# A change to a kernel

A Trainium2 kernel in Tile. Each change is traced through the code before it is run; then its result is given, and at the end why.

## The inputs

From the reference program:

~~~python
D_MODEL = 1024
BATCH = 1
SEQ = 512
DEPTH = 2
CHUNK = 64
Q_BLOCK = 128
NORM_EPS = 1e-6
CONV_K = 4
D_FF = 2816
N_MEM = 256
SSD_HEADS = 8
SSD_HEAD_DIM = 64
SSD_WIDTH = SSD_HEADS * SSD_HEAD_DIM
SSD_GROUPS = 2
SSD_STATE = 64
SSD_CONV_DIM = SSD_WIDTH + 2 * SSD_GROUPS * SSD_STATE
SSD_IN = SSD_WIDTH + SSD_CONV_DIM + SSD_HEADS
MLA_HEADS = 4
MLA_Q_LORA = 256
MLA_KV_LORA = 128
MLA_NOPE = 64
MLA_ROPE = 32
MLA_V = 64
MLA_WIDTH = MLA_HEADS * MLA_V
MLA_IN = MLA_Q_LORA + MLA_KV_LORA + MLA_ROPE
ROPE_THETA = 10000.0
GDN_HEADS = 4
GDN_DK = 64
GDN_DV = 64
GDN_QK_WIDTH = GDN_HEADS * GDN_DK
GDN_WIDTH = GDN_HEADS * GDN_DV
GDN_CONV_DIM = 2 * GDN_QK_WIDTH + GDN_WIDTH
GDN_IN = GDN_CONV_DIM + GDN_WIDTH + 2 * GDN_HEADS
D_MIX = SSD_WIDTH + MLA_WIDTH + GDN_WIDTH
IN_COLS = SSD_IN + MLA_IN + GDN_IN
XA_HEADS = 4
XA_HEAD_DIM = D_MODEL // XA_HEADS
N_NORMS = 9
FFN1_PRE = 0
FFN1_POST = 1
MIX_PRE = 2
MIX_POST = 3
MEM_NORM = 4
XA_PRE = 5
XA_POST = 6
FFN2_PRE = 7
~~~

The reference program's inputs, by name, type and shape:

~~~text
x: float32 [1, 512, 1024]
mem: float32 [1, 256, 1024]
positions: int32 [1, 512]
norm_g: float32 [2, 9, 1024]
ffn_w_up: float32 [2, 2, 1024, 5632]
ffn_w_down: float32 [2, 2, 2816, 1024]
w_in: float32 [2, 1024, 2736]
ssd_conv_w: float32 [2, 4, 768]
ssd_conv_b: float32 [2, 768]
ssd_dt_bias: float32 [2, 8]
ssd_a_log: float32 [2, 8]
ssd_d: float32 [2, 8]
ssd_norm_g: float32 [2, 512]
mla_q_norm_g: float32 [2, 256]
mla_w_uq: float32 [2, 256, 384]
mla_kv_norm_g: float32 [2, 128]
mla_w_ukv: float32 [2, 128, 512]
gdn_conv_w: float32 [2, 4, 768]
gdn_dt_bias: float32 [2, 4]
gdn_a_log: float32 [2, 4]
gdn_norm_g: float32 [2, 64]
w_out: float32 [2, 1024, 1024]
xa_w_q: float32 [2, 1024, 1024]
xa_w_kv: float32 [2, 1024, 2048]
xa_w_o: float32 [2, 1024, 1024]
~~~

## The kernel

This version passes the check below. Parts that the changes do not touch are left out, as marked.

~~~python
from contextlib import ExitStack
import numpy as np
import concourse.bass as bass
import concourse.tile as tile
from concourse import mybir
from concourse._compat import with_exitstack
F32 = mybir.dt.float32
F32R = mybir.dt.float32r
I32 = mybir.dt.int32
AF = mybir.ActivationFunctionType
ALU = mybir.AluOpType
AX = mybir.AxisListType
PSUM = bass.MemoryType.PSUM
P = 128
D = 1024
S = 512
NT = S // P
KD = D // P
FF = 2816
NF = FF // P
NM = 256
EPS = 1e-6
C_Z = 0
C_XBC = 512
C_DT = 1280
C_MLA = 1288
C_GDN = 1704
C_GZ = 2472
XA_SCALE = 256 ** -0.5
MLA_SCALE = 96 ** -0.5
NEG = -1.0e30
def bc(ap, axis, n):
    a = ap.unsqueeze(axis)
    shape = list(a.shape)
    shape[axis] = n
    return a.to_broadcast(shape)
def flat(ap):
    return ap.rearrange("p a b -> p (a b)")
def hf(ap, f):
    return ap.rearrange("p (j f) n -> p f j n", f=2)[:, f]
OUT_ORDER = [6, 7, 0, 1, 2, 3, 4, 5]
LAG = 80.0
class Clock:
    def __init__(self):
        self.t = dict.fromkeys("TVSG", 0.0)
        self.stream = None
    def op(self, e, cost):
        s = self.stream
        if s is None:
            self.t[e] += cost
            return
        start = self.t[e] if s.last == e else max(self.t[e], s.t + LAG)
        self.t[e] = start + cost
        s.t, s.last = max(s.t, start + cost), e
def free_size(ap):
    n = 1
    for d in ap.shape[1:]:
        n *= d
    return n
class Engine:
    def __init__(self, clock, key, eng):
        self.clock, self.key, self.eng = clock, key, eng
        self.table = None
    def __getattr__(self, name):
        f = getattr(self.eng, name)
        def call(*args, **kw):
            self.clock.op(self.key, self.cost(name, args, kw))
            return f(*args, **kw)
        return call
    def cost(self, name, args, kw):
        out = kw["out"] if "out" in kw else args[0]
        n = free_size(out)
        if self.key == "T":
            if name == "transpose":
                return 107.0
            m, k = free_size(args[1]), free_size(args[2])
            return max(0.83 * m, 0.417 * k) if args[1].dtype == F32R else 1.667 * max(m, k)
        if self.key == "V":
            src = kw.get("in_", kw.get("in0", args[1] if len(args) > 1 else None))
            n = max(n, free_size(src)) if hasattr(src, "shape") else n
            fast = name in ("tensor_copy", "tensor_scalar")
            return 75.0 + n * (0.55 if fast else 1.04)
        if self.key == "S":
            load = kw["func"] in (AF.Exp, AF.Silu) and kw["func"] != self.table
            if load:
                self.table = kw["func"]
            return 190.0 + 1280.0 * load + 0.83 * n + (93.0 if kw.get("accum_out") is not None else 0.0)
        if name == "dma_start":
            return 100.0
        if kw.get("op") == ALU.pow:
            return 300.0 + 165.0 * n
        return 180.0 + n * (2.1 if name == "tensor_tensor" else 1.1)
class Event:
    def __init__(self):
        self.t = None
class Stream:
    def __init__(self, gen, prio):
        self.gen, self.prio = gen, prio
        self.t, self.last, self.next = 0.0, None, "T"
        self.wait = None
        self.done = Event()
class Trunk:
    def __init__(self, ctx, tc, a):
        self.tc, self.nc, self.a = tc, tc.nc, a
        self.last = {}
        self.clock = Clock()
        self.T, self.V, self.SC, self.G = (Engine(self.clock, k, e) for k, e in (
            ("T", self.nc.tensor), ("V", self.nc.vector), ("S", self.nc.scalar), ("G", self.nc.gpsimd)))
        E = ctx.enter_context
        self.const = E(tc.tile_pool(name="const", bufs=1))
        self.main = E(tc.tile_pool(name="main", bufs=1))
        self.wp = E(tc.tile_pool(name="wp", bufs=1))
        self.gp = E(tc.tile_pool(name="gp", bufs=2))
        self.tmp = E(tc.tile_pool(name="tmp", bufs=1))
        self.st = E(tc.tile_pool(name="st", bufs=4))
        self.cur = E(tc.tile_pool(name="pa", bufs=4, space=PSUM))
        self.alt = E(tc.tile_pool(name="pb", bufs=4, space=PSUM))
        self.dr = E(tc.tile_pool(name="dr", bufs=1, space=bass.MemoryType.DRAM))
        self.h = [self.main.tile([P, D], F32, name=f"h{t}") for t in range(NT)]
        self.xhi = self.main.tile([P, KD, S], F32R, name="xhi")
        self.xlo = self.main.tile([P, KD, S], F32R, name="xlo")
    def sel(self, out, in_, pattern, base, mult, op):
        self.nc.gpsimd.affine_select(out=out, in_=in_, pattern=pattern, base=base,
                                     channel_multiplier=mult, compare_op=op, fill=0.0)
    def setup_early(self):
        nc, c = self.nc, self.const
        self.ones = c.tile([P, P], F32, name="ones")
        nc.gpsimd.memset(self.ones, 1.0)
        self.ident = c.tile([P, P], F32, name="ident")
        self.sel(self.ident, self.ones, [[-1, P]], 0, 1, ALU.is_equal)
        self.mhalf = c.tile([P, 1], F32, name="mhalf")
        nc.gpsimd.memset(self.mhalf, -0.5)
    def setup(self):
        nc, c = self.nc, self.const
        ones = self.ones
        self.tri = c.tile([P, P], F32, name="tri")
        self.sel(self.tri, ones, [[1, P]], 0, -1, ALU.is_ge)
        self.strict_r = c.tile([P, P], F32R, name="strict_r")
        self.sel(self.strict_r, ones, [[-1, P]], 0, 1, ALU.is_gt)
        self.strict = self.strict_r.bitcast(F32)
        m = c.tile([P, 8, 16], F32, name="bmask")
# ... lines 142 to 145 left out
        m = c.tile([P, 8, 16], F32, name="nmask")
# ... lines 147 to 150 left out
        for w in (16, 32):
            nb = P // (2 * w)
            m = c.tile([P, P], F32, name=f"off{w}")
# ... lines 154 to 161 left out
    def params(self):
        nc, c, a = self.nc, self.const, self.a
        L = 2
        rows = c.tile([P, P], F32, name="prow")
        r = 0
        self.pcol = {}
        def put(key, ap):
            nonlocal r
            n = ap.shape[0]
            nc.gpsimd.dma_start(out=rows[r:r + n, :], in_=ap)
            self.pcol[key] = r
            r += n
        for l in range(L):
# ... lines 175 to 179 left out
        self.pc = c.tile([P, r], F32, name="pc")
# ... lines 181 to 183 left out
        def bcast(*parts):
            t = c.tile([P, L, sum(n for _, n in parts)], F32, name="b_" + parts[0][0])
            o = 0
            for name, n in parts:
                nc.gpsimd.dma_start(out=t[:, :, o:o + n], in_=bc(a[name], 0, P))
                o += n
            return t
# ... lines 191 to 195 left out
        nc.vector.tensor_scalar(out=self.nega, in0=self.nega, scalar1=-1.0, scalar2=None, op0=ALU.mult)
    def pcv(self, key, l, j):
        k = self.pcol[(key, l)] + j
        return self.pc[:, k:k + 1]
    def rope(self):
        nc, c = self.nc, self.const
        with self.tc.tile_pool(name="rp", bufs=1) as rp:
            posi = rp.tile([P, NT], I32, name="posi")
            nc.gpsimd.dma_start(out=posi, in_=self.a["positions"].rearrange("b (t p) -> p (b t)", p=P))
            pos = rp.tile([P, NT], F32, name="pos")
            nc.vector.tensor_copy(pos, posi)
            inv = (np.float32(1.0) / (np.float32(10000.0) ** (np.arange(0, 32, 2, dtype=np.float32) / np.float32(32)))).astype(np.float32)
            ang = rp.tile([P, NT, 16], F32, name="ang")
            for j in range(16):
                nc.vector.tensor_scalar(out=ang[:, :, j], in0=pos, scalar1=float(inv[j]), scalar2=None, op0=ALU.mult)
            MAGIC = 1.5 * 2.0 ** 23
            k = rp.tile([P, NT, 16], F32, name="kk")
            kh = rp.tile([P, NT, 16], F32, name="kh")
# ... lines 214 to 226 left out
            PI = float(np.float32(np.pi))
            PI = PI if PI <= np.pi else float(np.nextafter(np.float32(PI), np.float32(0)))
            cc = rp.tile([P, NT, 16], F32, name="cc")
            wrap = rp.tile([P, NT, 16], F32, name="wrap")
# ... lines 231 to 233 left out
            for t in (ang, cc):
                ts(out=t, in0=t, scalar1=PI, scalar2=-PI, op0=ALU.min, op1=ALU.max)
            self.cos = c.tile([P, NT, 2, 16], F32, name="cos")
            self.sin = c.tile([P, NT, 2, 16], F32, name="sin")
# ... lines 238 to 240 left out
    def A(self, name="A"):
        return self.cur.tile([P, S], F32, name=name, tag="ps")
    def B(self, name="B"):
        return self.alt.tile([P, S], F32, name=name, tag="ps")
    def split(self, hi, lo, src):
        return [self.SC.activation(out=hi, in_=src, func=AF.Copy),
                self.V.tensor_tensor(out=lo, in0=src, in1=hi.bitcast(F32), op=ALU.subtract)]
    def in_order(self, key, ins):
        prev = self.last.get(key)
        if prev is not None:
            self.tc.add_manual_dep(ins.ins, prev.ins.name,
                                   mybir.DependencyInfo(mybir.DependencyClass.NoSync, mybir.DependencyReason.DATA),
                                   reason="in_order")
        self.last[key] = ins
    def raw(self, w, k0, nk, *cols):
        if len(cols) == 2 and isinstance(cols[0], int):
            cols = (cols,)
        n = sum(c[1] for c in cols)
        t = self.wp.tile([P, 1024], F32, name="wraw", tag="wraw", bufs=4)
        v = t[:, :nk * n].rearrange("p (k c) -> p k c", k=nk)
        o = 0
        for c0, m in cols:
            d = self.nc.sync.dma_start(out=v[:, :, o:o + m], in_=w[k0 * P:(k0 + nk) * P, c0:c0 + m].rearrange("(k p) c -> p k c", p=P))
            self.in_order("wd", d)
            o += m
        return v
    def parts(self, raw):
        nk, n = raw.shape[1:]
        m = nk * n
        hi = self.wp.tile([P, 1024], F32R, name="whi", tag="whi", bufs=3)[:, :m].rearrange("p (k c) -> p k c", k=nk)
        lo = self.wp.tile([P, 1024], F32R, name="wlo", tag="wlo", bufs=3)[:, :m].rearrange("p (k c) -> p k c", k=nk)
        sh, sl = self.split(flat(hi), flat(lo), flat(raw))
        self.in_order("wh", sh)
        self.in_order("wl", sl)
        return hi, lo
    def unit(self, *args):
        return self.parts(self.raw(*args))
    def gain(self, i, g):
        t = self.gp.tile([P, D], F32, name="gt", tag="gt")
        self.nc.gpsimd.dma_start(out=t, in_=bc(self.a["norm_g"][i, g], 0, P))
        return t
    def rstd(self, ss, n, c=1.0):
        G = self.G
        k = ss.shape[1]
        G.tensor_scalar(out=ss, in0=ss, scalar1=1.0 / (n * c * c), scalar2=EPS / (c * c), op0=ALU.mult, op1=ALU.add)
        G.tensor_tensor(out=ss, in0=ss, in1=self.mhalf.to_broadcast([P, k]) if k > 1 else self.mhalf, op=ALU.pow)
    def pre(self, src, g, hi, lo, t, bank=None):
        nc = self.nc
        ss = self.st.tile([P, 1], F32, name="ss1", tag="ss1")
        xn = self.tmp.tile([P, D], F32, name="xn", tag="xn")
        nc.scalar.activation(out=xn, in_=src, func=AF.Square, accum_out=ss)
        self.rstd(ss, D)
        nc.vector.scalar_tensor_tensor(out=xn, in0=src, scalar=ss, in1=g, op0=ALU.mult, op1=ALU.mult)
        for q in range(2):
            ps = (bank or self.A)("tp").rearrange("p (j n) -> p j n", j=4)
# ... lines 296 to 300 left out
    def post(self, t, ps, g, c):
        nc = self.nc
        ss2 = self.st.tile([P, 2], F32, name="ss2", tag="ss2")
        ss = self.st.tile([P, 1], F32, name="ss3", tag="ss3")
        y = self.tmp.tile([P, D], F32, name="y", tag="y")
        for q in range(2):
            nc.scalar.activation(out=y[:, q * 512:(q + 1) * 512], in_=ps[q], func=AF.Square, accum_out=ss2[:, q:q + 1])
        nc.gpsimd.tensor_tensor(out=ss, in0=ss2[:, 0:1], in1=ss2[:, 1:2], op=ALU.add)
        self.rstd(ss, D, c)
        for q in range(2):
            sl = slice(q * 512, (q + 1) * 512)
            nc.vector.scalar_tensor_tensor(out=y[:, sl], in0=ps[q], scalar=ss, in1=g[:, sl], op0=ALU.mult, op1=ALU.mult)
            nc.vector.tensor_tensor(out=self.h[t][:, sl], in0=self.h[t][:, sl], in1=y[:, sl], op=ALU.add)
    def mm3(self, out, w, k, x, first, last):
        mm = self.T.matmul
        mm(out, w[0][:, k], x[0], start=first, stop=False)
        mm(out, w[0][:, k], x[1], start=False, stop=False)
        mm(out, w[1][:, k], x[0], start=False, stop=last)
    def mm3x(self, outs, x, w, k, first, last):
        mm = self.T.matmul
        n = w[0].shape[-1] // len(outs)
        for a, b, f, e in ((0, 0, first, False), (0, 1, False, False), (1, 0, False, last)):
            for q, o in enumerate(outs):
                mm(o, x[a], w[b][:, k, q * n:(q + 1) * n], start=f, stop=e)
    def chan(self, ps, w, c0, c1, hi=None, lo=None):
        hi = self.xhi if hi is None else hi
        lo = self.xlo if lo is None else lo
        for k in range(KD):
            self.mm3(ps[:, c0:c1], w, k, (hi[:, k, c0:c1], lo[:, k, c0:c1]), k == 0, k == KD - 1)
    def chans(self, units, sink, nj):
        held = []
# ... lines 332 to 360 left out
    def down(self, x, w, nk, gpost, c, gpre, begun=None):
        order = list(range(nk))
        banks = (self.B, self.A)
        if begun is not None:
            first, order, units = begun
            units = [units[i] for i in sorted(units)[-3:]]
            banks = (self.A, self.B)
        for half in range(2):
            ts = (2 * half, 2 * half + 1)
            bank = banks[half]
            tail = []
            if half:
                order = order[::-1]
                tail = order[-3:]
            if begun is not None and not half:
                ps, todo = first, []
            else:
                ps, todo = {t: [bank("dn") for _ in range(2)] for t in ts}, order
            for i, k in enumerate(todo):
                u = units.pop(0) if begun is not None and units else self.unit(w, k, 1, 0, D)
                if k in tail:
                    tail[tail.index(k)] = (i, k, u)
# ... lines 383 to 385 left out
            for t in ts:
                for i, k, u in tail:
                    self.mm3x(ps[t], x(k, t), u, 0, i == 0, i == nk - 1)
                if half:
                    self.post(t, ps[t], gpost, c)
                    if gpre is not None:
                        self.pre(self.h[t], gpre, self.xhi, self.xlo, t, bank)
            if not half:
                for t in ts:
                    self.post(t, ps[t], gpost, c)
                if gpre is not None:
                    for t in ts:
                        self.pre(self.h[t], gpre, self.xhi, self.xlo, t, bank)
            if gpre is None:
                self.finish(ts)
        if begun is None:
            self.cur, self.alt = self.alt, self.cur
    def finish(self, ts):
        for t in ts:
            self.nc.sync.dma_start(out=self.a["out"][0, t * P:(t + 1) * P, :], in_=self.h[t])
    def ffn(self, l, j, gpost, gnext):
        nc, tc = self.nc, self.tc
        wup, wdown = self.a["ffn_w_up"][l, j], self.a["ffn_w_down"][l, j]
        with tc.tile_pool(name="ffn", bufs=1, reuse_waits="tile") as pool:
            hid = []
            gate = []
            def sink(i, ps):
                if i % 2 == 0:
                    gate.append(ps)
                    return
                sg = pool.tile([P, S], F32, name="sg", tag="sg", bufs=1)
                hh = pool.tile([P, S], F32, name="hh", tag="hh", bufs=2)
                nc.scalar.activation(out=sg, in_=gate.pop(), func=AF.Silu)
                nc.vector.tensor_tensor(out=hh, in0=sg, in1=ps, op=ALU.mult)
                t = pool.tile([P, 2, S], F32R, name=f"hid{i // 2}")
                self.split(t[:, 0], t[:, 1], hh)
                hid.append(t)
# ... lines 423 to 425 left out
    def mixer(self, l, gains):
        nc, tc, a = self.nc, self.tc, self.a
        self.l, self.w = l, a["w_in"][l]
        self.hd = self.dr.tile([NT, P, D], F32, name=f"hd{l}")
        for t in range(NT):
            nc.sync.dma_start(out=self.hd[t], in_=self.h[t])
        self.zs = [self.h[t][:, 0:512] for t in range(NT)]
        self.zg = [self.h[t][:, 512:768] for t in range(NT)]
        self.wTs = [self.h[t][:, 768:1024].rearrange("p (j n) -> p j n", j=2) for t in range(NT)]
        with tc.tile_pool(name="mx", bufs=1, reuse_waits="tile") as mx:
            self.mx = mx
            ET = mybir.EngineType
            with tc.manual_schedule(engines={ET.PE, ET.DVE, ET.Activation, ET.Pool}):
                weave = Weave(self)
                weave.run()
            for t in range(NT):
                nc.sync.dma_start(out=self.h[t], in_=self.hd[t])
            gpost, gnext = self.gain(*gains[0]), self.gain(*gains[1]) if gains[1] else None
            self.down(lambda k, t: (self.xhi[:, k, t * P:(t + 1) * P], self.xlo[:, k, t * P:(t + 1) * P]),
                      a["w_out"][l], KD, gpost, 1.0, gnext, (self.out_ps, OUT_ORDER, weave.u))
    def cross(self, l, gpost, gnext):
        nc, tc, a = self.nc, self.tc, self.a
        V, G, SC, T = nc.vector, nc.gpsimd, nc.scalar, nc.tensor
        with tc.tile_pool(name="xa", bufs=1, reuse_waits="tile") as xa:
            oT = xa.tile([P, 2, KD, S], F32R, name="oT")
            kT = xa.tile([P, KD, NM], F32, name="xkT")
            vt = xa.tile([P, 2, D], F32, name="xvt")
            with tc.tile_pool(name="xm", bufs=1, reuse_waits="tile") as xm:
                gm = xm.tile([P, D], F32, name="gm")
                G.dma_start(out=gm, in_=bc(a["norm_g"][l, 4], 0, P))
                mhi = xm.tile([P, KD, NM], F32R, name="mhi")
                mlo = xm.tile([P, KD, NM], F32R, name="mlo")
                for i in range(2):
                    mt = xm.tile([P, D], F32, name="mt", tag="mt", bufs=1)
# ... lines 460 to 477 left out
            with tc.tile_pool(name="xh", bufs=1, reuse_waits="tile") as xh:
                qts = {}
                def sink(i, ps):
                    h, m = divmod(i, 2)
                    if m == 0:
                        qts[h] = xh.tile([P, 2, S], F32, name="xq", tag="xq", bufs=2)
                    SC.activation(out=qts[h][:, m], in_=ps, func=AF.Copy)
                    if m == 1:
                        self.xhead(xh, h, qts[h], kT, vt, oT)
# ... lines 487 to 489 left out
    def xhead(self, xh, h, qT, kT, vt, oT):
        nc = self.nc
        V, G, SC, T = nc.vector, nc.gpsimd, nc.scalar, nc.tensor
        pr = xh.tile([P, NT, NM], F32, name="xp", tag="xp", bufs=2)
        su = xh.tile([P, NT], F32, name="xsu", tag="xsu", bufs=2)
        mx = xh.tile([P, NT], F32, name="xmx", tag="xmx", bufs=2)
        for q in range(2):
            ps = self.B("xs").rearrange("p (t n) -> p t n", t=2)
            for i in range(2):
                t = 2 * q + i
                for m in range(2):
                    T.matmul(ps[:, i], qT[:, m, t * P:(t + 1) * P], kT[:, 2 * h + m], start=(m == 0), stop=(m == 1))
            V.tensor_reduce(out=mx[:, 2 * q:2 * q + 2], in_=ps, axis=AX.X, op=ALU.max)
            G.tensor_scalar(out=mx[:, 2 * q:2 * q + 2], in0=mx[:, 2 * q:2 * q + 2], scalar1=-XA_SCALE, scalar2=0.0, op0=ALU.mult, op1=ALU.add)
            for i in range(2):
                t = 2 * q + i
                SC.activation(out=pr[:, t], in_=ps[:, i], func=AF.Exp, scale=XA_SCALE, bias=mx[:, t:t + 1], accum_out=su[:, t:t + 1])
            V.reciprocal(out=su[:, 2 * q:2 * q + 2], in_=su[:, 2 * q:2 * q + 2])
            for i in range(2):
                t = 2 * q + i
                V.tensor_scalar(out=pr[:, t], in0=pr[:, t], scalar1=su[:, t:t + 1], scalar2=None, op0=ALU.mult)
        pT = xh.tile([P, 2, S], F32, name="xpT", tag="xpT", bufs=2)
# ... lines 512 to 524 left out
    def run(self):
        self.setup_early()
        g = self.gain(0, 0)
        for t in range(NT):
            self.nc.sync.dma_start(out=self.h[t], in_=self.a["x"][0, t * P:(t + 1) * P, :])
            self.pre(self.h[t], g, self.xhi, self.xlo, t)
        self.setup()
        for l in range(2):
            self.ffn(l, 0, self.gain(l, 1), self.gain(l, 2))
            self.mixer(l, ((l, 3), (l, 5)))
            self.cross(l, self.gain(l, 6), self.gain(l, 7))
            self.ffn(l, 1, self.gain(l, 8), self.gain(1, 0) if l == 0 else None)
class Weave:
    def __init__(self, trunk):
        self.k = k = trunk
        self.T, self.V, self.S, self.G = k.T, k.V, k.SC, k.G
        self.streams = []
        self.ev = {}
        self.room = {"cur": 4, "b": 4, "w": 3, "t1": 6, "t2": 4, "sr": 2, "pair": 5, "yv": 2, "xdt": 2, "o": 2,
                     "prep": 2, "cv": 4, "am": 4}
        self.pairs = [0, 1, 2, 3, 4]
        self.yvs = [0, 1]
        self.free_banks = [0] * 4
        self.lent = {}
        self.claim = True
        self.u = {}
    def spawn(self, gen, prio):
        s = Stream(gen, prio)
        cur = self.k.clock.stream
        s.t = cur.t if cur is not None else 0.0
        self.streams.append(s)
        return s.done
    def event(self, name):
        return self.ev.setdefault(name, Event())
    def fire(self, name):
        self.event(name).t = self.k.clock.stream.t
    def delay(self, t):
        self.k.clock.stream.t += t
    def free(self, **kw):
        for k, n in kw.items():
            self.room[k] += n
    def ready(self, s):
        w = s.wait
        if isinstance(w, Event):
            return w.t is not None
        return w is None or all(self.room[k] >= n for k, n in w.items())
    def start(self, s):
        clock = self.k.clock
        t = max(s.t, s.wait.t) if isinstance(s.wait, Event) else s.t
        e = s.next
        return t if e is None else max(clock.t[e], t if s.last == e else t + LAG)
    def run(self):
        clock = self.k.clock
        base = max(clock.t.values())
        for e in clock.t:
            clock.t[e] = base
        self.begin()
        for s in self.streams:
            s.t = base
        while self.streams:
            best = None
            for s in sorted(self.streams, key=lambda s: s.prio):
                if self.ready(s):
                    t = self.start(s)
                    if best is None or t < best[0] - 1.0:
                        best = (t, s)
            assert best is not None, [(s.gen.__name__, s.wait) for s in self.streams]
            s = best[1]
            if isinstance(s.wait, Event):
                s.t, s.last = max(s.t, s.wait.t), None
            elif s.wait is not None:
                for k, n in s.wait.items():
                    self.room[k] -= n
            s.wait = s.next = None
            clock.stream = s
            try:
                y = next(s.gen)
                if isinstance(y, str):
                    s.next = y
                else:
                    s.wait = self.event(y) if isinstance(y, tuple) else y
            except StopIteration:
                self.streams.remove(s)
                s.done.t = s.t
            clock.stream = None
    def t1(self, name, shape=None):
        return self.k.mx.tile(shape or [P, 4, 64], F32, name=name, tag="t1", bufs=6)
    def t2(self, name, shape=None):
        return self.k.mx.tile(shape or [P, 4, P], F32, name=name, tag="t2", bufs=4)
    def pair(self):
        i = self.pairs.pop()
        if i == 4:
            t = self.k.tmp.tile([P, 2, 4, P], F32, name="xn", tag="xn")
        else:
            t = self.k.mx.tile([P, 2, 4, P], F32, name=f"pair{i}")
        return i, t[:, 0], t[:, 1]
    def unpair(self, *ids):
        self.pairs.extend(ids)
        self.free(pair=len(ids))
    def bank(self, name):
        i = self.free_banks.pop()
        ps = (self.k.A if i else self.k.B)(name)
        self.lent[id(ps)] = (i, ps)
        return ps
    def drop(self, *banks):
        for ps in banks:
            i, _ = self.lent.pop(id(ps))
            self.put(i)
    def put(self, i):
        if i and self.claim:
            self.free(cur=1)
        else:
            self.free_banks.append(i)
            self.free(b=1)
    def reclaim(self):
        self.claim = True
        while 1 in self.free_banks:
            self.free_banks.remove(1)
            self.room["b"] -= 1
            self.free(cur=1)
    def split(self, hi, lo, src):
        yield "S"
        self.S.activation(out=hi, in_=src, func=AF.Copy)
        yield "V"
        self.V.tensor_tensor(out=lo, in0=src, in1=hi.bitcast(F32), op=ALU.subtract)
    def rstd(self, ss, n):
        yield "G"
        self.k.rstd(ss, n)
    def seg(self, hl, t, h0, out):
# ... lines 654 to 656 left out
        for i, (e, E) in enumerate((("V", self.V), ("G", self.G))):
            r = k.mx.tile([P, 4, P], F32R, name="sr", tag="sr", bufs=2)
            yield e
            E.tensor_tensor(out=r, in0=bc(k.tri, 1, 4), in1=bc(hl[:, i, t, h0:h0 + 4].bitcast(F32), 2, P), op=ALU.mult)
            yield "T"
            self.T.matmul(ps, k.strict_r, flat(r), start=(i == 0), stop=(i == 1))
        self.free(sr=2)
        yield "S"
        self.S.activation(out=flat(out), in_=ps, func=AF.Exp)
        self.drop(ps)
    def conv(self, y, ps, key, m, bias):
        k, l = self.k, self.k.l
        yield "S"
        self.S.activation(out=y, in_=ps, func=AF.Copy, scale=k.pcv(key, l, 18 + m))
        yield "V"
        for i in range(1, 4):
            self.V.scalar_tensor_tensor(out=y[:, i:], in0=ps[:, :S - i], scalar=k.pcv(key, l, (3 - i) * 6 + m),
                                        in1=y[:, i:], op0=ALU.mult, op1=ALU.add)
        self.put(1)
        yield "S"
        self.S.activation(out=y, in_=y, func=AF.Silu, **({"bias": bias} if bias is not None else {}))
    def begin(self):
        k = self.k
        mx = k.mx
        k.gd = mx.tile([P, NT, 16], F32, name="gd")
        k.yvs = k.tmp.tile([P, 2, 8, 64], F32, name="y", tag="y")
        k.qkv = [mx.tile([P, 12, 64], F32, name=f"qkv{t}") for t in range(NT)]
        k.ss8 = [mx.tile([P, 8], F32, name=f"ss8_{t}") for t in range(NT)]
        k.qdT = mx.tile([P, 2, S], F32, name="qdT")
        k.BC = [mx.tile([P, S], F32, name=f"BC{i}") for i in range(2)]
        k.cx, k.cv, k.Am, k.QK, k.ut, k.kTs, k.cq = {}, {}, {}, {}, {}, {}, []
        k.scr1 = k.dr.tile([NT, P, 4, 16], F32, name=f"scr1_{k.l}")
        k.scr2 = k.dr.tile([2, 2, 64, 256], F32, name=f"scr2_{k.l}")
# ... lines 690 to 694 left out
        for h in range(2):
            self.spawn(self.solve(h), 4 + 0.1 * h)
        for t in range(NT):
            self.spawn(self.inverse(t), 3 + 0.1 * t)
# ... lines 699 to 703 left out
    def feed(self):
# ... lines 705 to 713 left out
        for i in range(len(todo)):
            if i == n:
                yield ("cq",)
            while len(raws) < min(len(todo), i + (4 if i < n - 4 else 2)):
                if len(raws) == n:
                    k.wq = k.wp.tile([P, 1024], F32, name="wraw", tag="wraw", bufs=4)[:, :768].rearrange("p (k c) -> p k c", k=2)
# ... lines 720 to 727 left out
        k, T = self.k, self.T
        def chan(ps, u, c0, c1):
            for kk in range(KD):
                if kk % 2 == 0:
                    yield "T"
                k.mm3(ps[:, c0:c1], u, kk, (k.xhi[:, kk, c0:c1], k.xlo[:, kk, c0:c1]), kk == 0, kk == KD - 1)
# ... lines 734 to 748 left out
        held = []
# ... lines 750 to 796 left out
    def gconv(self, i, ps):
        k, T, V, SC = self.k, self.T, self.V, self.S
        yield {"cv": 1}
        k.cv[i] = k.mx.tile([P, S], F32, name="cv", tag="cv", bufs=4)
# ... lines 801 to 823 left out
        self.free(cv=2)
    def gz(self, ps):
        k, V, G, SC = self.k, self.V, self.G, self.S
# ... lines 827 to 838 left out
    def gates(self):
        k, T, V, SC = self.k, self.T, self.V, self.S
        mx, l = k.mx, k.l
        yield ("gates",)
        beta = mx.tile([P, NT, 4], F32, name="beta")
        x1, z, s, q, p = (mx.tile([P, NT, 12], F32, name="sp" + c) for c in "xzsqp")
# ... lines 845 to 859 left out
        V.scalar_tensor_tensor(out=p, in0=p, scalar=1.0, in1=s, op0=ALU.add, op1=ALU.mult)
        V.tensor_scalar(out=x1, in0=x1, scalar1=0.0, scalar2=None, op0=ALU.max)
        V.scalar_tensor_tensor(out=p, in0=p, scalar=2.0, in1=x1, op0=ALU.mult, op1=ALU.add)
        V.tensor_tensor(out=q, in0=p, in1=bc(k.nega[:, l, :], 1, NT), op=ALU.mult)
# ... lines 864 to 867 left out
        for i, w in enumerate((k.tri, k.strict, k.ones)):
            T.matmul(ps[:, i * m:(i + 1) * m], w, flat(q), start=True, stop=True)
        e = mx.tile([P, 3, NT, 12], F32, name="ed")
        hl = mx.tile([P, 2, NT, 12], F32R, name="hl")
# ... lines 872 to 879 left out
        fac = mx.tile([P, NT, 8], F32, name="fac")
        gdec = mx.tile([P, NT, 2], F32, name="gdec")
        k.sdec = mx.tile([P, NT, 4], F32, name="sdec")
# ... lines 883 to 893 left out
    def gtile(self, t):
        k, T, V, G, SC = self.k, self.T, self.V, self.G, self.S
        mx = k.mx
# ... lines 897 to 900 left out
        G.tensor_scalar(out=rn[:, 0:4], in0=rn[:, 0:4], scalar1=64.0, scalar2=64 * EPS, op0=ALU.mult, op1=ALU.add)
        G.tensor_scalar(out=rn[:, 4:8], in0=rn[:, 4:8], scalar1=1.0, scalar2=EPS, op0=ALU.mult, op1=ALU.add)
        G.tensor_tensor(out=rn, in0=rn, in1=k.mhalf.to_broadcast([P, 8]), op=ALU.pow)
        yield "V"
        V.tensor_tensor(out=x[:, 0:8], in0=x[:, 0:8], in1=bc(rn, 2, 64), op=ALU.mult)
        yield ("dec",)
        yield {"t1": 3, "t2": 2, "am": 1}
        beta, fac, ge = k.beta, k.fac, k.ed
        E = self.t2("E")
        yield from self.seg(k.hl, t, 0, E)
        yield "G"
        G.tensor_tensor(out=E, in0=E, in1=bc(k.tri, 1, 4), op=ALU.mult)
# ... lines 913 to 919 left out
        yield "T"
        for ps, o, src in ((p1, 0, flat(x[:, 4:8])), (p2, 256, flat(x[:, 0:4])), (p2, 0, flat(kb)), (p1, 256, flat(qd))):
            for j in range(2):
                T.transpose(ps[:, o + j * P:o + j * P + P], src[:, j * P:(j + 1) * P], k.ident)
        yield "S"
        SC.activation(out=flat(kT), in_=p1[:, 0:256], func=AF.Copy)
        SC.activation(out=rT.rearrange("p j x n -> p x j n"), in_=p2.rearrange("p (x j n) -> p x j n", x=2, j=2), func=AF.Copy)
        SC.activation(out=k.qdT[:, :, t * P:(t + 1) * P], in_=p1[:, 256:512].rearrange("p (j n) -> p j n", j=2), func=AF.Copy)
        self.drop(p1, p2)
        self.free(t1=2)
        A = k.Am[t] = mx.tile([P, 4, P], F32, name="Am", tag="Am", bufs=4)
        Q = k.QK[t] = mx.tile([P, 4, P], F32, name="QK", tag="QK", bufs=4)
        for f in range(2):
# ... lines 933 to 936 left out
            for j in range(2):
                T.matmul(ps[:, j], kT[64 * f:64 * f + 64, j, :], rT[64 * f:64 * f + 64, j], start=True, stop=True)
            yield "V"
            V.tensor_tensor(out=hf(A, f), in0=ps[:, :, 0], in1=hf(E, f), op=ALU.mult)
            V.tensor_tensor(out=hf(Q, f), in0=ps[:, :, 1], in1=hf(E, f), op=ALU.mult)
            self.drop(pk)
        self.free(t1=1, t2=1)
        dm = self.t2("dm", [P, 4, 8, 16])
        d16 = mx.tile([P, 4, 16], F32, name="d16", tag="d16", bufs=1)
        yield "V"
        V.tensor_tensor(out=dm, in0=A.rearrange("p h (b j) -> p h b j", b=8), in1=bc(k.nmask, 1, 4), op=ALU.mult)
        V.tensor_reduce(out=d16, in_=dm.rearrange("p h b j -> p h j b"), axis=AX.X, op=ALU.add)
        yield "G"
        G.dma_start(out=k.scr1[t], in_=d16)
        self.free(t2=1)
        G.tensor_tensor(out=x[:, 0:4], in0=x[:, 4:8], in1=bc(fac[:, t, 4:8], 2, 64), op=ALU.mult)
        G.tensor_tensor(out=x[:, 4:8], in0=x[:, 4:8], in1=bc(ge[:, 1, t, 0:4], 2, 64), op=ALU.mult)
        self.fire(("d16", t))
        yield ("qkv", 2, t)
        yield "G"
        G.tensor_tensor(out=x[:, 8:12], in0=x[:, 8:12], in1=bc(beta[:, t], 2, 64), op=ALU.mult)
    def solve(self, half):
        k, V, G = self.k, self.V, self.G
        mx = k.mx
        yield ("d16", 2 * half)
        yield ("d16", 2 * half + 1)
        yield {"t1": 1}
        Bn = mx.tile([64, 16, 16], F32, name="Bn", tag="Bn", bufs=1)
        U0 = mx.tile([64, 16, 16], F32, name="U0", tag="U0", bufs=1)
        p0 = flat(self.t1("p0")[0:64]).rearrange("p (i j) -> p i j", j=16)
        pr = p0[:, 0:15]
        yield "G"
        for h in range(4):
            G.dma_start(out=Bn[16 * h:16 * h + 16],
                        in_=k.scr1[2 * half:2 * half + 2, :, h, :].rearrange("t (b i) j -> (t b) i j", i=16))
        k.sel(U0, k.ones[0:64, 0:1].unsqueeze(2).to_broadcast([64, 16, 16]), [[1, 16], [-1, 16]], 0, 0, ALU.is_equal)
        self.delay(2500.0)
        for i in range(14, -1, -1):
            n = 15 - i
            yield "V"
            V.tensor_tensor(out=pr[:, :n, :n], in0=U0[:, i + 1:, i + 1:], in1=bc(Bn[:, i, i + 1:], 2, n), op=ALU.mult)
            yield "V"
            V.tensor_reduce(out=U0[:, i, i + 1:], in_=pr[:, :n, :n].rearrange("p k j -> p j k"), axis=AX.X, op=ALU.add)
        yield "V"
        V.tensor_copy(p0, U0.rearrange("p i j -> p j i"))
        ut = mx.tile([P, 2, 8, 16], F32, name="ut", tag="ut", bufs=2)
        yield "G"
        for x in range(2):
            G.dma_start(out=k.scr2[half, x], in_=flat((U0, p0)[x]))
        for x in range(2):
            G.dma_start(out=ut[:, x], in_=k.scr2[half, x].rearrange("(g b) (i j) -> (b i) g j", b=8, j=16))
        self.free(t1=1)
        self.delay(5000.0)
        k.ut[half] = ut
        self.fire(("ut", half))
    def inverse(self, t):
        k, T, V, G, SC = self.k, self.T, self.V, self.G, self.S
        yield ("ut", t // 2)
        yield {"pair": 2}
        A, x = k.Am[t], k.qkv[t]
# ... lines 997 to 999 left out
        G.tensor_tensor(out=Ao, in0=A, in1=bc(k.offm[16], 1, 4), op=ALU.mult)
        yield "V"
        for i, dst in ((1, Tm), (0, U)):
            src = k.ut[t // 2][:, i].rearrange("p (h t) j -> p t h j", h=4)[:, t % 2]
            V.tensor_tensor(out=dst.rearrange("p h (b j) -> p h b j", b=8), in0=bc(src, 2, 8),
                            in1=bc(k.bmask, 1, 4), op=ALU.mult)
        v4 = lambda ps: ps.rearrange("p (h n) -> p h n", h=4)
        for wd in (16, 32):
# ... lines 1008 to 1010 left out
            for h in range(4):
                T.matmul(v4(py)[:, h], Ao[:, h], Tm[:, h], start=True, stop=True)
            yield "S"
            SC.activation(out=flat(Y), in_=py, func=AF.Copy)
            self.drop(py)
            if wd == 16:
# ... lines 1017 to 1023 left out
            for h in range(4):
                T.matmul(pt[sl, h, sl], U[sl, h, sl], Y[sl, h, sl], start=True, stop=True)
            for h in range(4):
                T.matmul(pu[:, h], Y[:, h], U[:, h], start=True, stop=True)
            yield "V"
            V.tensor_tensor(out=Tm[sl, :, sl], in0=Tm[sl, :, sl], in1=pt[sl, :, sl], op=ALU.subtract)
# ... lines 1030 to 1032 left out
        py = self.bank("iy")
        yield "T"
        for h in range(4):
            T.matmul(v4(py)[64:128, h, 0:64], A[0:64, h, 64:128], Tm[0:64, h, 0:64], start=True, stop=True)
        self.free(am=1)
        yield "S"
        SC.activation(out=Y[64:128, :, 0:64], in_=v4(py)[64:128, :, 0:64], func=AF.Copy)
# ... lines 1040 to 1043 left out
        for h in range(4):
            T.matmul(v4(pu)[0:64, h, 0:64], Y[64:128, h, 0:64], U[64:128, h, 64:128], start=True, stop=True)
        yield "S"
        SC.activation(out=U[0:64, :, 64:128], in_=v4(pu)[0:64, :, 0:64], func=AF.Copy, scale=-1.0)
# ... lines 1048 to 1051 left out
        for h in range(4):
            T.matmul(pv[:, h * 64:(h + 1) * 64], U[:, h], x[:, 8 + h, :], start=True, stop=True)
        for h in range(4):
            j, f = divmod(h, 2)
            T.matmul(pw[64 * f:64 * f + 64, j * P:(j + 1) * P], x[:, h, :], U[:, h], start=True, stop=True)
        yield "S"
        SC.activation(out=flat(x[:, 8:12]), in_=pv[:, :256], func=AF.Copy)
        SC.activation(out=k.wTs[t], in_=pw[:, :256].rearrange("p (j n) -> p j n", j=2), func=AF.Copy, scale=-1.0)
        self.drop(pv, pw)
        self.unpair(i1, i2)
        self.fire(("uw", t))
    def rec(self):
        k, T, V, G, SC = self.k, self.T, self.V, self.G, self.S
        St = None
        for t in range(NT):
            yield ("uw", t)
            x, wT = k.qkv[t], k.wTs[t]
            if t:
# ... lines 1070 to 1072 left out
                for f in range(2):
                    for j in range(2):
                        T.matmul(bk[f][:, j * 64:j * 64 + 64], wT[64 * f:64 * f + 64, j, :], St[64 * f:64 * f + 64, j, :], start=True, stop=True)
                yield "V"
                for f in range(2):
# ... lines 1078 to 1081 left out
            if t < NT - 1:
# ... lines 1083 to 1085 left out
                for h in range(4):
                    j, f = divmod(h, 2)
                    T.matmul(ps[64 * f:64 * f + 64, j * 64:j * 64 + 64], x[:, 4 + h, :], x[:, 8 + h, :], start=True, stop=True)
                Sn = k.mx.tile([P, 2, 64], F32, name="Sg", tag="Sg", bufs=3)
                yield "V"
# ... lines 1091 to 1098 left out
    def gout(self, t, St):
        k, T, V, G, SC = self.k, self.T, self.V, self.G, self.S
        mx = k.mx
# ... lines 1102 to 1104 left out
        o = mx.tile([P, 4, 64], F32, name="o", tag="o", bufs=2)
# ... lines 1106 to 1120 left out
        rn = mx.tile([P, 4], F32, name="orn", tag="orn", bufs=2)
# ... lines 1122 to 1124 left out
        self.free(t1=1)
# ... lines 1126 to 1135 left out
        self.free(o=1)
# ... lines 1137 to 1140 left out
    def sconv(self, i, ps):
        k = self.k
        if i < 4:
            yield {"cv": 1}
        y = k.mx.tile([P, S], F32, name="cv", tag="cv", bufs=4) if i < 4 else k.BC[i - 4]
        yield from self.conv(y, ps, "scw", i, k.pcv("scb", k.l, i))
        k.cx[i] = y
        self.fire(("xs", i))
    def sz(self, ps):
        k, SC = self.k, self.S
        for t in range(NT):
            yield "S"
            SC.activation(out=k.zs[t], in_=ps[t], func=AF.Silu)
            self.put(1)
            self.fire(("z", t))
    def ssd(self, t):
        k, T, V, G, SC = self.k, self.T, self.V, self.G, self.S
        mx, l, BC = k.mx, k.l, k.BC
# ... lines 1159 to 1170 left out
        xdt = mx.tile([P, 8, 64], F32, name="xdt", tag="xdt", bufs=2)
# ... lines 1172 to 1193 left out
        self.free(t1=1)
        yield {"b": 1}
        pb = self.bank("py")
        py = pb.rearrange("p (h d) -> p h d", d=64)
# ... lines 1198 to 1205 left out
        if t < NT - 1:
# ... lines 1207 to 1212 left out
            Bt = mx.tile([P, P], F32, name="Bt", tag="Bt", bufs=1)
# ... lines 1214 to 1224 left out
            Hn = mx.tile([P, 4, 64], F32, name="Hn", tag="Hn", bufs=3)
# ... lines 1226 to 1238 left out
        self.free(xdt=1)
# ... lines 1240 to 1257 left out
        ss = mx.tile([P, 2], F32, name="sss", tag="sss", bufs=2)
# ... lines 1259 to 1263 left out
        self.free(t1=2)
# ... lines 1265 to 1278 left out
        self.free(yv=1)
        self.fire(("sy", t))
    def mproj(self, ps):
        k, V, G, SC = self.k, self.V, self.G, self.S
        mx = k.mx
        yield {"w": 1}
        for t in range(NT):
            if t % 2 == 0:
                c2 = k.wp.tile([P, 1024], F32, name="cq", tag=("whi", "wlo")[t // 2], bufs=3)
                k.cq += [c2[:, 0:416], c2[:, 416:832]]
            cq, p = k.cq[t], ps[t]
            ss = mx.tile([P, 2], F32, name="mss", tag="mss", bufs=4)
# ... lines 1291 to 1297 left out
        k, V, G, SC = self.k, self.V, self.G, self.S
        cq = k.cq[t]
        yield "G"
        G.tensor_scalar(out=ss[:, 0:1], in0=ss[:, 0:1], scalar1=0.5, scalar2=0.0, op0=ALU.mult, op1=ALU.add)
# ... lines 1302 to 1309 left out
    def mla(self):
        k, nc, a = self.k, self.k.nc, self.k.a
        gt = k.gp.tile([P, D], F32, name="gt", tag="gt")
        k.sng, k.wkv = gt[:, 0:512], gt[:, 512:1024]
        nc.sync.dma_start(out=k.sng, in_=bc(a["ssd_norm_g"][k.l], 0, P))
        nc.sync.dma_start(out=k.wkv, in_=a["mla_w_ukv"][k.l])
        k.vt = k.gp.tile([P, D], F32, name="gt", tag="gt").rearrange("p (t h d) -> p t h d", t=NT, h=4)
        yield ("proj",)
        for t in range(NT):
            self.spawn(self.prep(t), 30 + t)
    def prep(self, t):
        k, T, V, G, SC = self.k, self.T, self.V, self.G, self.S
        mx, l = k.mx, k.l
# ... lines 1323 to 1344 left out
        T.matmul(pk, cT[2], k.wkv, start=True, stop=True)
# ... lines 1346 to 1349 left out
        R = self.t1("R", [P, 5, 2, 16])
# ... lines 1351 to 1368 left out
        self.free(t1=3)
# ... lines 1370 to 1377 left out
        kT = k.kTs[t] = mx.tile([P, 4, P], F32, name="mkT", tag="Am", bufs=4)[0:96]
# ... lines 1379 to 1383 left out
        self.free(t2=2)
# ... lines 1385 to 1390 left out
        self.free(prep=1, t2=1)
    def head(self, t, h, qT):
        k, T, V, G, SC = self.k, self.T, self.V, self.G, self.S
        mx = k.mx
# ... lines 1395 to 1405 left out
        mx1 = mx.tile([P, 1], F32, name="mx1", tag="mx1", bufs=8)
        su = mx.tile([P, 1], F32, name="su", tag="su", bufs=8)
# ... lines 1408 to 1439 left out
_INS = ['x', 'mem', 'positions', 'norm_g', 'ffn_w_up', 'ffn_w_down', 'w_in', 'ssd_conv_w', 'ssd_conv_b',
# ... lines 1441 to 1443 left out
_OUTS = [((1, 512, 1024), 'float32')]
@with_exitstack
def trunk_kernel(ctx: ExitStack, tc: tile.TileContext, *aps):
    a = dict(zip(_INS + ["out"], aps))
    Trunk(ctx, tc, a).run()
def kernel(**inputs):
# ... lines 1450 to 1455 left out
    arrays, args = {}, []
    for name in _INS:
        arr = _np.ascontiguousarray(inputs[name])
        arrays[f"in_{name}_dram"] = arr
        args.append(nc.dram_tensor(f"in_{name}_dram", arr.shape, _mybir.dt.from_np(arr.dtype), kind="ExternalInput").ap())
    for i, (shape, dtype) in enumerate(_OUTS):
        dt = _mybir.dt.from_np(_np.dtype(dtype))
        args.append(nc.dram_tensor(f"out_{i}_dram", shape, dt, kind="ExternalOutput").ap())
# ... lines 1464 to 1469 left out
~~~

## The check

Each version is built for the chip and then run in the instruction-level simulator with its race detector on. The run must end, and the outputs must be finite and agree with the reference within bounds. A version can fail by a data race, a semaphore race, a deadlock, NaN or inf, wrong values, a read of memory that it has not written, or a refusal by the build. The simulator fills memory that was never written with NaN and refuses most reads of bytes that still belong to an earlier tile. Tile gives a tile its slot at its first write; tiles of one tag take their slots in the order in which the code first writes them, while other ready work may be reordered; a deadlock over slots is found when the kernel is built. The race detector takes semaphore waits and drains, with what follows from them, as order. Queue order serves between TensorE's matmuls and transposes, except in the row-tile case below; on another engine it does not order a compute instruction's write after an earlier compute instruction's read, whatever the distance. It also counts as data races, when nothing orders them, two engines on one PSUM bank and 32-partition quadrant, reads included; two matmuls from different row tiles of one tiling mode into one bank and quadrant; and two Pool instructions in which different Q7 cores both read or both write the same 16 partitions, the cores being counted from each operand's start partition. A wait on an engine's compute instruction covers its earlier compute instructions. Most reads of SBUF or PSUM bytes last written under another tensor's name are refused, padding included.

## Change 1, to the kernel above

~~~diff
--- before.py
+++ after.py
@@ -39,7 +39,8 @@
 def hf(ap, f):
     return ap.rearrange("p (j f) n -> p f j n", f=2)[:, f]
 OUT_ORDER = [6, 7, 0, 1, 2, 3, 4, 5]
-LAG = 80.0
+LAG = {"TT": 60.0, "TV": 200.0, "TS": 200.0, "TG": 220.0, "VT": 230.0, "VV": 130.0, "VS": 200.0, "VG": 160.0,
+       "ST": 250.0, "SV": 150.0, "SS": 180.0, "SG": 180.0, "GT": 230.0, "GV": 100.0, "GS": 200.0, "GG": 100.0}
 class Clock:
     def __init__(self):
         self.t = dict.fromkeys("TVSG", 0.0)
@@ -49,9 +50,11 @@
         if s is None:
             self.t[e] += cost
             return
-        start = self.t[e] if s.last == e else max(self.t[e], s.t + LAG)
-        self.t[e] = start + cost
-        s.t, s.last = max(s.t, start + cost), e
+        start = self.t[e]
+        if s.fresh:
+            start, s.fresh = s.start(e, start), False
+        self.t[e] = s.t = start + cost
+        s.last = e
 def free_size(ap):
     n = 1
     for d in ap.shape[1:]:
@@ -73,36 +76,36 @@
         if self.key == "T":
             if name == "transpose":
                 return 107.0
-            m, k = free_size(args[1]), free_size(args[2])
-            return max(0.83 * m, 0.417 * k) if args[1].dtype == F32R else 1.667 * max(m, k)
+            return 0.417 * max(n, 256) if args[1].dtype == F32R else 1.667 * n
         if self.key == "V":
             src = kw.get("in_", kw.get("in0", args[1] if len(args) > 1 else None))
             n = max(n, free_size(src)) if hasattr(src, "shape") else n
-            fast = name in ("tensor_copy", "tensor_scalar")
-            return 75.0 + n * (0.55 if fast else 1.04)
+            fast = name in ("tensor_copy", "tensor_scalar") and src.space != PSUM
+            return 60.0 + n * (0.52 if fast else 1.06)
         if self.key == "S":
             load = kw["func"] in (AF.Exp, AF.Silu) and kw["func"] != self.table
             if load:
                 self.table = kw["func"]
-            return 190.0 + 1280.0 * load + 0.83 * n + (93.0 if kw.get("accum_out") is not None else 0.0)
-        if name == "dma_start":
-            return 100.0
+            return 55.0 + 1280.0 * load + 0.83 * n + (190.0 if kw.get("accum_out") is not None else 0.0)
         if kw.get("op") == ALU.pow:
             return 300.0 + 165.0 * n
-        return 180.0 + n * (2.1 if name == "tensor_tensor" else 1.1)
+        return 60.0 + n * (1.9 if name == "tensor_tensor" else 1.1)
 class Event:
     def __init__(self):
         self.t = None
 class Stream:
     def __init__(self, gen, prio):
         self.gen, self.prio = gen, prio
-        self.t, self.last, self.next = 0.0, None, "T"
+        self.t, self.last, self.next, self.fresh = 0.0, None, None, True
         self.wait = None
         self.done = Event()
+    def start(self, e, free):
+        return max(free, self.t + (LAG[self.last + e] if self.last else 250.0))
 class Trunk:
     def __init__(self, ctx, tc, a):
         self.tc, self.nc, self.a = tc, tc.nc, a
         self.last = {}
+        self.manual = False
         self.clock = Clock()
         self.T, self.V, self.SC, self.G = (Engine(self.clock, k, e) for k, e in (
             ("T", self.nc.tensor), ("V", self.nc.vector), ("S", self.nc.scalar), ("G", self.nc.gpsimd)))
@@ -246,6 +249,9 @@
         return [self.SC.activation(out=hi, in_=src, func=AF.Copy),
                 self.V.tensor_tensor(out=lo, in0=src, in1=hi.bitcast(F32), op=ALU.subtract)]
     def in_order(self, key, ins):
+        if self.manual:
+            self.last[key] = None
+            return
         prev = self.last.get(key)
         if prev is not None:
             self.tc.add_manual_dep(ins.ins, prev.ins.name,
@@ -435,9 +441,11 @@
         with tc.tile_pool(name="mx", bufs=1, reuse_waits="tile") as mx:
             self.mx = mx
             ET = mybir.EngineType
-            with tc.manual_schedule(engines={ET.PE, ET.DVE, ET.Activation, ET.Pool}):
+            with tc.manual_schedule(engines={ET.PE, ET.DVE, ET.Activation, ET.Pool, ET.SP}):
+                self.manual = True
                 weave = Weave(self)
                 weave.run()
+                self.manual = False
             for t in range(NT):
                 nc.sync.dma_start(out=self.h[t], in_=self.hd[t])
             gpost, gnext = self.gain(*gains[0]), self.gain(*gains[1]) if gains[1] else None
@@ -569,10 +577,10 @@
             return w.t is not None
         return w is None or all(self.room[k] >= n for k, n in w.items())
     def start(self, s):
-        clock = self.k.clock
-        t = max(s.t, s.wait.t) if isinstance(s.wait, Event) else s.t
         e = s.next
-        return t if e is None else max(clock.t[e], t if s.last == e else t + LAG)
+        if e is None:
+            return max(s.t, s.wait.t) if isinstance(s.wait, Event) else s.t
+        return s.start(e, self.k.clock.t[e])
     def run(self):
         clock = self.k.clock
         base = max(clock.t.values())
@@ -591,11 +599,12 @@
             assert best is not None, [(s.gen.__name__, s.wait) for s in self.streams]
             s = best[1]
             if isinstance(s.wait, Event):
-                s.t, s.last = max(s.t, s.wait.t), None
+                if s.wait.t > s.t:
+                    s.t, s.last = s.wait.t, None
             elif s.wait is not None:
                 for k, n in s.wait.items():
                     self.room[k] -= n
-            s.wait = s.next = None
+            s.wait, s.next, s.fresh = None, None, True
             clock.stream = s
             try:
                 y = next(s.gen)
@@ -947,7 +956,7 @@
         V.tensor_tensor(out=dm, in0=A.rearrange("p h (b j) -> p h b j", b=8), in1=bc(k.nmask, 1, 4), op=ALU.mult)
         V.tensor_reduce(out=d16, in_=dm.rearrange("p h b j -> p h j b"), axis=AX.X, op=ALU.add)
         yield "G"
-        G.dma_start(out=k.scr1[t], in_=d16)
+        k.nc.sync.dma_start(out=k.scr1[t], in_=d16)
         self.free(t2=1)
         G.tensor_tensor(out=x[:, 0:4], in0=x[:, 4:8], in1=bc(fac[:, t, 4:8], 2, 64), op=ALU.mult)
         G.tensor_tensor(out=x[:, 4:8], in0=x[:, 4:8], in1=bc(ge[:, 1, t, 0:4], 2, 64), op=ALU.mult)
@@ -967,7 +976,7 @@
         pr = p0[:, 0:15]
         yield "G"
         for h in range(4):
-            G.dma_start(out=Bn[16 * h:16 * h + 16],
+            k.nc.sync.dma_start(out=Bn[16 * h:16 * h + 16],
                         in_=k.scr1[2 * half:2 * half + 2, :, h, :].rearrange("t (b i) j -> (t b) i j", i=16))
         k.sel(U0, k.ones[0:64, 0:1].unsqueeze(2).to_broadcast([64, 16, 16]), [[1, 16], [-1, 16]], 0, 0, ALU.is_equal)
         self.delay(2500.0)
@@ -982,9 +991,9 @@
         ut = mx.tile([P, 2, 8, 16], F32, name="ut", tag="ut", bufs=2)
         yield "G"
         for x in range(2):
-            G.dma_start(out=k.scr2[half, x], in_=flat((U0, p0)[x]))
+            k.nc.sync.dma_start(out=k.scr2[half, x], in_=flat((U0, p0)[x]))
         for x in range(2):
-            G.dma_start(out=ut[:, x], in_=k.scr2[half, x].rearrange("(g b) (i j) -> (b i) g j", b=8, j=16))
+            k.nc.sync.dma_start(out=ut[:, x], in_=k.scr2[half, x].rearrange("(g b) (i j) -> (b i) g j", b=8, j=16))
         self.free(t1=1)
         self.delay(5000.0)
         k.ut[half] = ut
~~~

### Trace

1. The diff, hunk by hunk.
 - `LAG` becomes a table of 16 two-letter keys.
 - `Clock.op` takes the lag only when `s.fresh`.
 - `Engine.cost` gets new constants, reads `src.space`, and loses its `dma_start` case.
 - `Stream` gains `fresh` and `start`, and `next` begins as None.
 - `Trunk.manual` is added; `in_order` then stores None and returns.
 - `manual_schedule` also takes `ET.SP`; `manual` is set around the weave.
 - `Weave.start` and `Weave.run` use the new lag model.
 - `gtile` writes `scr1` from `d16` through `nc.sync`.
 - `solve` loads `Bn` and does the `scr2` write and read through `nc.sync`.
 - No shape, pool, tag, bank or `room` count changes.

2. Question: can the new Python fail on a key or a name? `s.last` is one of T, V, S, G or None, and so is `e`. The table has TT, TV, TS, TG, VT, VV, VS, VG, ST, SV, SS, SG, GT, GV, GS and GG, all 16 pairs. None is handled by `if self.last else 250.0`. `Weave.start` returns before calling `s.start` when `e is None`, so a new stream with `next = None` is legal. With no stream, `op` returns before it reads `fresh`.

3. Cost function. For matmul, `args[0]` is the output, so `n` exists, and `args[1].dtype` was read before. A DMA left on `self.G` in an unseen line would fall to `60.0 + n * 1.1`; that needs only `out`. For V, `src.space` is read only where the name is `tensor_copy` or `tensor_scalar`. Printed calls are `V.tensor_copy(p0, U0.rearrange(...))`, where `args[1]` is the view, and `V.tensor_scalar(... in0=x1 ...)`, where it is the tile. Whether both objects carry `space` is not shown. An access pattern knows its tensor and memory space, but the attribute name cannot be settled from the printed lines; a small risk remains.

4. Clock hand run. A stream at `t=1000`, `last="V"`, yields "T" with `clock.t["T"]=900`: start is 1230. A second matmul in the same step has `fresh=False` and follows directly. After `yield "G"` in `solve`, no wrapped Pool op runs. `fresh` is set True again at the next resume, so nothing stale carries over. These numbers choose the emission order only; data dependencies are still tracked from accesses.

5. Question: does leaving out the `in_order` edges let weight tiles be written in another order? Inside the weave, ACT, DVE and now SP follow program order, which gives the same order for "wh", "wl" and "wd". After the weave `last[key]` is None, so the first later load has no edge to the last one inside. Tiles of one tag are first written in code order all the same, and slot reuse waits for the old tile's readers. The missing edge is a scheduling hint, not a guard on bytes.

6. Question: can SP in program order block on a `wraw` slot for ever? `feed` is partly left out, but its loop limit is printed. At i=0 raws 0 to 3 are loaded, four slots. At i=1 raw 4 takes the slot of raw 0, read by the splits of iteration 0 if the unit is split in its own iteration, which is in the unseen part. At i=n-5 raws reach n-1. From i=n-4 the lookahead is 2, so nothing loads until i=n-1, where `k.wq` and raw n are taken: live are n-1, wq and n, three of four. At i=n live are n, n+1 and wq, again three. The count fits, and each load waits on work emitted before it.

7. `gt` tiles. `mla` loads `k.sng` and `k.wkv` on sync, now in fixed SP order. The two older `gt` tiles are the gains of the preceding `ffn`, whose readers were all emitted before the weave. The SP queue may stall there but not for ever.

8. DMA legality. `d16` is [128, 4, 16] F32 into an F32 DRAM tile. `Bn[16h:16h+16]` reads `(t b)`: t steps 128*64 = 8192 elements and b steps 16*64 = 1024, and 8*1024 = 8192, so they fuse to 16 partitions. In `ut[:, x]`, b steps 256 and i steps 16, and 16*16 = 256, so `(b i)` fuses to 128. No cast, accumulate or transpose is present; the Trainium skill ties the first two to the Pool queue and allows plain copies on SP. Runs are at most 128*8 = 1024 for `ut`, far below 65,535 per engine.

9. Ordering of DRAM scratch. `scr2` is written and then read on the same SP queue. The Trainium skill's DMA page says two DMAs on one queue are not ordered, only the completion semaphore is. `scr1` and `scr2` are tiles of `k.dr`, so Tile tracks the write and the read and emits that wait for HWDGE as it does for SWDGE. `self.delay` was never the guard. The same holds for `Bn` being read by V after its load.

10. `d16` has one slot and no `room` entry. Two gtiles can interleave: V writes d16 of tile 0, V is asked to write d16 of tile 1, then the `scr1` DMA of tile 0 is emitted. V blocks at the second write until that DMA finishes. On Pool the DMA sat behind Pool arithmetic that could wait on V. On SP it sits behind weight loads, whose waits are on splits emitted earlier. The move narrows this cycle.

11. `Bn` and `U0` have one slot and only `{"t1": 1}` is asked. If `solve(1)` starts before `solve(0)` is emitted to its end, `k.sel(U0...)` on Pool waits for the `scr2` DMA of `U0` in `solve(0)`. That DMA is now on SP, behind the `Bn` load of `solve(1)`, which waits for the V reads of `solve(0)`. Those V ops can sit behind another stream's V op that needs Pool: a cycle is possible.

12. Does it happen? The V ops of `solve(0)` cost 30*60 for overhead, 2*1.06*1240 ≈ 2630 for elements and about 30*130 = 3900 for VV lag, so 8.3 µs after the 2.5 µs delay. The old model gave about 4.8 µs, so the window widens. `solve(1)` must wait for `("d16", 2)` and `("d16", 3)`. Each gtile takes `t1: 3, t2: 2` from 6 and 4, so two run at once and tiles 2 and 3 follow tiles 0 and 1. A gtile's Pool work is about 1033 ns in `seg`, 1033 for E, 1620 for the pow on `rn`, and three 256-element ops at about 546, roughly 5 µs, hence about 10 µs for two. The margin is thin, and priorities and parts of `gtile` and `begin` are left out, so the overlap is neither shown nor excluded.

13. PSUM banks and `pair` buffers remain guarded by `room`, `bank`, `drop` and `unpair`, which are counts independent of the cost model. `h` is saved to `hd` before and restored after, with accesses to the same tiles tracked. Arithmetic and accumulation order within each stream are unchanged, so values should not move.

14. Weighing. No certain fault appears. The leading risk is a slot cycle on `Bn`/`U0` under the new emission order, reported at build; next is the `space` attribute. The riskiest new access is the `scr2` write followed by its read on SP, closed by `k.scr2 = k.dr.tile(...)`, a tracked tile. The forecast is a pass, with deadlock as the main alternative.

Verdict before the run: it passes the check (chance of passing: 70 in 100).

### Result

The version deadlocked.

~~~text
DeadlockException: Deadlock detected!
Tile U0_3973 (needed by I-3983, InstTensorScalarAffineSelect from kernel.py::126) is waiting for a slot of tag 'U0' (without tag= or offset=, a tile's tag is its name) of pool 'mx' (bufs=1); all of that tag's slots are held by U0_3836.
Tile Bn_3972 (needed by I-3979, InstDMACopy from kernel.py::979) is waiting for a slot of tag 'Bn' (without tag= or offset=, a tile's tag is its name) of pool 'mx' (bufs=1); all of that tag's slots are held by Bn_3835.
If the tiles on a line above must be live at the same time, raise bufs= for their tag or give some of them another tag.
  line 1473, in kernel: with _tile.TileContext(nc) as tc:
~~~

## Trying a fix

Step 11 found it: SP's I-3979 wants Bn_3972 while Bn_3835 holds the slot, and Pool's I-3983 wants U0_3973 against U0_3836. Counting `solve` in `room` until its `scr2` DMAs are emitted needs no space; `d16` has the same gap before its `scr1` DMA.

~~~diff
--- before.py
+++ after.py
@@ -550,5 +550,5 @@
         self.ev = {}
         self.room = {"cur": 4, "b": 4, "w": 3, "t1": 6, "t2": 4, "sr": 2, "pair": 5, "yv": 2, "xdt": 2, "o": 2,
-                     "prep": 2, "cv": 4, "am": 4}
+                     "prep": 2, "cv": 4, "am": 4, "sv": 1}
         self.pairs = [0, 1, 2, 3, 4]
         self.yvs = [0, 1]
@@ -956,6 +956,6 @@
         V.tensor_tensor(out=dm, in0=A.rearrange("p h (b j) -> p h b j", b=8), in1=bc(k.nmask, 1, 4), op=ALU.mult)
         V.tensor_reduce(out=d16, in_=dm.rearrange("p h b j -> p h j b"), axis=AX.X, op=ALU.add)
+        k.nc.sync.dma_start(out=k.scr1[t], in_=d16)
         yield "G"
-        k.nc.sync.dma_start(out=k.scr1[t], in_=d16)
         self.free(t2=1)
         G.tensor_tensor(out=x[:, 0:4], in0=x[:, 4:8], in1=bc(fac[:, t, 4:8], 2, 64), op=ALU.mult)
@@ -970,5 +970,5 @@
         yield ("d16", 2 * half)
         yield ("d16", 2 * half + 1)
-        yield {"t1": 1}
+        yield {"t1": 1, "sv": 1}
         Bn = mx.tile([64, 16, 16], F32, name="Bn", tag="Bn", bufs=1)
         U0 = mx.tile([64, 16, 16], F32, name="U0", tag="U0", bufs=1)
@@ -995,5 +995,5 @@
         for x in range(2):
             k.nc.sync.dma_start(out=ut[:, x], in_=k.scr2[half, x].rearrange("(g b) (i j) -> (b i) g j", b=8, j=16))
-        self.free(t1=1)
+        self.free(t1=1, sv=1)
         self.delay(5000.0)
         k.ut[half] = ut
~~~

The second `solve` is emitted only after every reader of the first one's `Bn` and `U0`, so both slot waits point to earlier work. The `scr1` DMA now follows its reduction without a yield. The holder of `sv` asks for no further room, so no room cycle arises, and no space is added. The later start shifts the emission order, and left-out lines may hide another single-slot cycle; a pass remains likely. Chance of passing: 77 in 100.

The patched version passed the check.

The run confirms that the two edits together pass the build and the simulator; it was not run on a chip. The `sv` count cures the slot cycle. It gives up emitting the later `solve` stream's `Bn` loads and `U0` select while the earlier stream is unfinished, and keeps the whole change. The `scr1` hoist closes a gap visible in the code, but no run tested it alone, so its need is unproven.

## Why change 1 failed

A first write waits until its tag's slot is released, and under `manual_schedule` Pool, DVE and SP keep the emitted order. So no access that the old tile's release needs may stand behind that waiting first write, either in a queue or through what the access itself waits for. Emitting every access of the old tile before the new tile's first write is enough if every other wait in these queues also points to earlier work.

Before the change no count kept the two `solve` streams apart. Only the old emission timing did, and the new `LAG` table and costs altered it. The message does not name the edge that closes the cycle; it is likely a V instruction of the new half or another stream, ahead of the older half's remaining V reads.

On a chip. The build stops while the instructions are being ordered, so no program exists and nothing reaches a chip.

On a chip. The build stops while the instructions are being ordered, so no program exists and nothing reaches a chip.

The trace in hindsight. Step 12 weighed the overlap of step 11 by a rough estimate, and step 14 forecast a pass with it still open.

Step 12 assumed that "tiles 2 and 3 follow tiles 0 and 1", with the second pair waiting for the first. The printed `gtile` gives room back early: `self.free(t1=2)` after the transposes, `self.free(t1=1, t2=1)` after the Q and A products, then `self.free(t2=1)`, all before `self.fire(("d16", t))`. A later tile can thus start before an earlier one fires, so the 10 µs separation was not established. Its 8.3 µs also left out competition for V and the final copy.

Step 11 stressed that the DMA "is now on SP". In the passing kernel the `scr2` DMA was on Pool, so it would have stood behind an overlapping select on the same engine, and overlap would have been fatal there too. That history made the retimed cost model the change to distrust.

Step 10's claim that the move "narrows this cycle" was not run; the patched version removes the yield between the `d16` write and its DMA. Step 6 is wrong that "nothing loads until i=n-1": n-1 raws are loaded by i=n-5, and at i=n-2 the limit `i + 2` is n, so the raw of index n-1 loads there; its conclusion that the count fits is not affected.

To carry over. When a change retimes a cost model that decides emission order under `manual_schedule`, check that every tag with fewer slots than concurrent streams has a `room` entry held until the tile's last access is emitted, or an event that keeps the streams apart, or no yield between its first write and that access. Where none of these holds, show that no access of the old tile can end up behind the new tile's first write. Where only timing keeps the streams apart, count the overlap as the expected failure.
